# A change to a kernel

A Trainium2 kernel in Tile. Each change is traced through the code before it is run; then its result is given, and at the end why.

## The inputs

From the reference program:

~~~python
D_MODEL = 1024
BATCH = 1
SEQ = 128
DEPTH = 1
DEC_BATCH = 1
DEC_SEQ = 1024
PAST_LEN = 128
GRID_W = 64
HEAD_DIM = 64
D_A = D_MODEL
N_HEADS_A = D_A // HEAD_DIM
D_B = D_MODEL // 2
POOL_WINDOWS = (2, 4, 8, 16)
POOL_GROUPS = 4
POOL_GROUP_DIM = D_B // POOL_GROUPS
LORA_W = 64
LORA_A = 64
LORA_G = 128
D_FF = 2816
N_MOD = 9
SHIFT_W = 3 * D_A + 2 * LORA_W + 2 * LORA_A + LORA_G
MIX_IN = SHIFT_W + D_B + 2 * D_MODEL
ALPHA = (2 * DEPTH) ** 0.25
BETA = (8 * DEPTH) ** -0.25
LN_EPS = 1e-5
GN_EPS = 64e-5
kernel_name = 'hybrid_rwkv7_pool_diffusion_step'
_drawn_inputs = setup_inputs
def setup_inputs(seed: int = 0) -> dict:
    key = jax.random.key(seed)
    ks = jax.random.split(key, 32)
    f32 = jnp.float32
    nrm = lambda k, shape, scale: jax.random.normal(k, shape, f32) * scale
    return {
        'x_prompt': nrm(ks[0], (BATCH, SEQ, D_MODEL), 1.0),
        'x_sample': nrm(ks[1], (DEC_BATCH, DEC_SEQ, D_MODEL), 1.0),
        'c': nrm(ks[2], (DEC_BATCH, D_MODEL), 1.0),
        'state_rwkv': nrm(ks[3], (DEC_BATCH, DEPTH, 2, N_HEADS_A, HEAD_DIM, HEAD_DIM), 0.5),
        'c_ctx': nrm(ks[4], (D_MODEL,), 1.0),
        'w_mod': nrm(ks[5], (DEPTH, D_MODEL, N_MOD * D_MODEL), D_MODEL ** -0.5),
        'b_mod': nrm(ks[6], (DEPTH, N_MOD * D_MODEL), 0.01),
        'ln_g': 1.0 + nrm(ks[7], (DEPTH, 3, D_MODEL), 0.05),
        'ln_b': nrm(ks[8], (DEPTH, 3, D_MODEL), 0.02),
        'ffn_in': nrm(ks[9], (DEPTH, 2, D_MODEL, 2 * D_FF), D_MODEL ** -0.5),
        'ffn_out': nrm(ks[10], (DEPTH, 2, D_FF, D_MODEL), BETA * D_FF ** -0.5),
        'w_mix_in': nrm(ks[11], (DEPTH, D_MODEL, MIX_IN), D_MODEL ** -0.5),
        'mu_shift': jax.random.uniform(ks[12], (DEPTH, SHIFT_W), f32),
        'w0': nrm(ks[13], (DEPTH, 2, D_A), 0.5),
        'w_up': nrm(ks[14], (DEPTH, 2, LORA_W, D_A), LORA_W ** -0.5),
        'a0': nrm(ks[15], (DEPTH, 2, D_A), 0.5),
        'a_up': nrm(ks[16], (DEPTH, 2, LORA_A, D_A), LORA_A ** -0.5),
        'g_up': nrm(ks[17], (DEPTH, LORA_G, D_A), LORA_G ** -0.5),
        'k_k': 0.85 + nrm(ks[18], (DEPTH, D_A), 0.05),
        'k_a': 1.0 + nrm(ks[19], (DEPTH, D_A), 0.05),
        'r_k': nrm(ks[20], (DEPTH, N_HEADS_A, HEAD_DIM), 0.1),
        'lnx_g': 1.0 + nrm(ks[21], (DEPTH, D_A), 0.05),
        'lnx_b': nrm(ks[22], (DEPTH, D_A), 0.02),
        'w_o_rwkv': nrm(ks[23], (DEPTH, D_A, D_MODEL), BETA * D_A ** -0.5),
        'w_pool': nrm(ks[24], (DEPTH, POOL_GROUPS, POOL_GROUP_DIM, POOL_GROUP_DIM), POOL_GROUP_DIM ** -0.5),
        'pool_scale': 1.0 + nrm(ks[25], (DEPTH, D_B), 0.05),
        'w_o_pool': nrm(ks[26], (DEPTH, D_B, D_MODEL), BETA * D_B ** -0.5),
        'w_out': nrm(ks[27], (DEPTH, D_MODEL, D_MODEL), BETA * D_MODEL ** -0.5),
    }
def setup_inputs(seed=0):
    import zlib
    import numpy as np
    out = dict(_drawn_inputs(seed))
    spreads = {}
    factors = {'state_rwkv': 8.0, 'b_mod': 3.043, 'lnx_g': 25.742, 'lnx_b': 64.0, 'pool_scale': 8.0}
    for name, (base, spread) in spreads.items():
        noise = np.random.default_rng([zlib.crc32(name.encode()), seed]).standard_normal(out[name].shape)
        drawn = base * np.exp(spread * noise) if base else spread * noise
        out[name] = __import__('jax').numpy.asarray(drawn.astype(out[name].dtype))
    for name, factor in factors.items():
        out[name] = (out[name] * factor).astype(out[name].dtype)
    return out
~~~

## The kernel

This version passes the check below. Parts that the changes do not touch are left out, as marked.

~~~python
import math
from contextlib import ExitStack
import concourse.bass as bass
import concourse.tile as tile
from concourse import mybir
from concourse._compat import with_exitstack
F32 = mybir.dt.float32
F32R = mybir.dt.float32r
AF = mybir.ActivationFunctionType
ALU = mybir.AluOpType
AX = mybir.AxisListType
PSUM = bass.MemoryType.PSUM
DRAM = bass.MemoryType.DRAM
P = 128
TAIL = 4
MODS = 3
EARLY = 8
AHEAD = 60
SPREAD = (7, 7, 6, 6, 0)
PWGAP = 4
GAP = 3
HOLD = (lambda l, q: l[0], lambda l, q: q[0], lambda l, q: q[1])
LAG = 3
GAPR = 2
PER = 1
TENG = "pv"
EW = 128 + 1040
D = 1024
KT = 8
T = 1152
TC = 128
BN = 384
PADW = 1300
NB = 3
CH = 64
NCHUNK = T // CH
NFF = 22
H = 16
NP = 8
NSHIFT = 27
ALPHA = 2.0 ** 0.25
LN_EPS = 1e-5
GN_EPS = 64e-5
CDEC = math.exp(-0.5)
SEGS = {0: ((0, 128, 0), (128, 384, 1)), 1: ((0, 384, 1),), 2: ((0, 384, 1),)}
WINDOWS = (2, 4, 8, 16)
PO = {}
# ... lines 48 to 52 left out
NPAR = _o
@with_exitstack
def tile_step(ctx: ExitStack, tc: tile.TileContext, I: dict, O: dict):
    nc = tc.nc
    V, A, G, S, PE = nc.vector, nc.scalar, nc.gpsimd, nc.sync, nc.tensor
    cpool = ctx.enter_context(tc.tile_pool(name="cpool", bufs=1))
    dram = ctx.enter_context(tc.tile_pool(name="scr", bufs=1, space=DRAM))
    par = cpool.tile([P, NPAR], F32, name="par")
    S.dma_start(par, I["par"])
    cst = cpool.tile([P, 3, P], F32, name="cst")
    S.dma_start(cst, I["cst"])
    ident, ones, bd = cst[:, 0, :], cst[:, 1, :], cst[:, 2, :]
    eps_ln = cpool.tile([P, 1], F32, name="eps_ln")
    G.memset(eps_ln, LN_EPS)
    half = cpool.tile([P, 8], F32, name="half")
    G.memset(half, -0.5)
    lna = cpool.tile([P, 2, 16], F32, name="lna")
    for i, nm in enumerate(("ln_g", "ln_b")):
        V.tensor_scalar(lna[:, i, :], par[:, PO[nm]:PO[nm] + 16], ALPHA, None, ALU.mult)
    lnh = cpool.tile([P, 2, 2, 8, 2], F32, name="lnh")
    mod = cpool.tile([P, 72, 2], F32, name="mod")
    hb0 = cpool.tile([P, 32], F32, name="hb0")
    V.tensor_scalar(hb0, par[:, PO["w0"]:PO["w0"] + 32], 0.5, None, ALU.mult)
    oka = cpool.tile([P, 8], F32, name="oka")
    V.tensor_scalar(oka, par[:, PO["k_a"]:PO["k_a"] + 8], -1.0, 1.0, ALU.mult, ALU.add)
    def pcol(name, i):
        return par[:, PO[name] + i:PO[name] + i + 1]
    def mcol(i, kt, seg):
        return mod[:, i * 8 + kt, seg:seg + 1]
    x1_d = [dram.tile([P, KT, BN], F32, name=f"x1_{b}") for b in range(NB)]
    ak_d = [[dram.tile([6, P, NP, 256], F32, name=f"ak_{d}_{b}") for b in range(NB)] for d in range(2)]
    vt_d = [dram.tile([BN, D], F32, name=f"vt_{b}") for b in range(NB)]
    bon_d = [[dram.tile([P, 4, BN], F32, name=f"bon_{h}_{b}") for b in range(NB)] for h in range(2)]
    gab_d = [[dram.tile([P, 2, BN], F32, name=f"gab_{n}_{b}") for b in range(NB)] for n in range(8)]
    y_d = [[[dram.tile([P, 512], F32, name=f"y_{d}_{hb}_{t}") for t in range(9)] for hb in range(2)] for d in range(2)]
    yn_d = [[dram.tile([P, 4, BN], F32, name=f"yn_{hb}_{b}") for b in range(NB)] for hb in range(2)]
    qd_d = [[[dram.tile([2, 4, 6, 2, 32, 32], F32, name=f"qd_{d}_{hb}_{b}") for b in range(NB)] for hb in range(2)] for d in range(2)]
    nd_d = [[[dram.tile([32, 4, 6, 2, 32], F32, name=f"nd_{d}_{hb}_{b}") for b in range(NB)] for hb in range(2)] for d in range(2)]
    wi_d = [dram.tile([P, 16, 64], F32, name=f"wi_{u}") for u in range(18)]
    h2_d = [[dram.tile([P, KT, BN], F32, name=f"h2_{b}_{i}") for i in range(2)] for b in range(NB)]
    u_d = [dram.tile([P, T], F32, name=f"u_{g}") for g in range(4)]
    pin_d = [dram.tile([P, T], F32, name=f"pin_{g}") for g in range(4)]
    dn_d = [dram.tile([P, T], F32, name=f"dn_{i}") for i in range(4)]
    gd_d = dram.tile([P, T], F32, name="gd_d")
    class Weights:
        def __init__(self, pool, units, look=1, raw=2, hl=3, eng="pv", more=None):
            self.more = more
            self.pool, self.units, self.look, self.raw, self.hl, self.eng = pool, units, look, raw, hl, eng
            self.got = []
        def get(self, i, look=None):
            look = self.look if look is None else look
            while len(self.got) < min(len(self.units), i + 1 + look):
                j = len(self.got)
                src, w = self.units[j]
                r = self.pool.tile([P, D], F32, name="wr", tag="wr", bufs=self.raw)
                pl = self.more if self.more is not None and j % 4 > 1 else self.pool
                S.dma_start(r[:, :w], src)
                h = pl.tile([P, D], F32R, name="wh", tag="wh", bufs=self.hl)
                l = pl.tile([P, D], F32R, name="wl", tag="wl", bufs=self.hl)
# ... lines 112 to 115 left out
            return self.got[i]
    def mm3(ps, pairs, first=True, last=True):
        n = len(pairs)
        for k, (wh, wl, xh, xl) in enumerate(pairs):
            PE.matmul(ps, wh, xh, start=first and k == 0, stop=False)
            PE.matmul(ps, wh, xl, start=False, stop=False)
            PE.matmul(ps, wl, xh, start=False, stop=last and k == n - 1)
    def w3(w, kt):
        return w[:, kt * P:(kt + 1) * P]
    def split(t, hb, lb, kt, eng):
        A.copy(hb[:, kt, :], t)
        eng.tensor_tensor(lb[:, kt, :], t, hb[:, kt, :].bitcast(F32), ALU.subtract)
    class Norm:
        def __init__(self, b, acc, li, pl, psum, nt, hs=None, dst=None, per=1, last=False):
            self.b, self.acc, self.li, self.pl, self.psum, self.nt, self.hs, self.dst, self.per, self.last = b, acc, li, pl, psum, nt, hs, dst, per, last
        def t(self, nm):
            return self.pl.tile([P, BN], F32, name=nm, tag="t", bufs=self.nt)
# ... lines 133 to 146 left out
        def run(self):
            b, acc, li = self.b, self.acc, self.li
            yield
            mp = self.psum.tile([P, 512], F32, name="lnm", tag="aux")
# ... lines 151 to 168 left out
            vp = self.psum.tile([P, 512], F32, name="lnv", tag="aux")
            for i in range(3):
                PE.matmul(vp[:, i:i + 1], sq[0][:, i * P:(i + 1) * P], ones[:, 0:1], start=True, stop=True, skip_group_check=True)
            vr = cpool.tile([P, 3], F32, name="lnvr", tag="lnvr", bufs=2)
# ... lines 173 to 179 left out
            rp = self.psum.tile([P, 512], F32, name="lnr", tag="aux")
# ... lines 181 to 221 left out
    def tick():
        for e in list(pending):
            if next(e[1], "end") == "end":
                pending.remove(e)
    def need(b):
        while any(e[0] == b for e in pending):
            tick()
    def start(nm):
        pending.append((nm.b, nm.run()))
        next(pending[-1][1])
    def ffn(which, hs, accs, W, pl, tpl, psum, gate_i, norm, nt, hook=None, order_b=(0, 1, 2), lead=None, h1=None):
        gs = {}
        def gtiles(j, bs):
            t = [pl.tile([P, EW], F32R, name=nm, tag=nm, bufs=3) for nm in ("gh", "gl")]
            for b in bs:
                gs[j, b] = t
        def gate(j, b, pg, pu):
            sg = tpl.tile([P, BN], F32, name="sg", tag="t", bufs=nt)
            A.activation(sg, pg[:, :BN], AF.Silu)
            lastv[0] = V.tensor_tensor(sg, sg, pu[:, :BN], ALU.mult)
            sl = slice(b * BN, (b + 1) * BN)
            A.copy(gs[j, b][0][:, sl], sg)
            G.tensor_tensor(gs[j, b][1][:, sl], sg, gs[j, b][0][:, sl].bitcast(F32), ALU.subtract)
        def gu(j, a, c, b):
            if hs is not h1:
                need(b)
            pp = [psum.tile([P, 512], F32, name="pg", tag="mm") for _ in range(2)]
            for w, ps in zip((a, c), pp):
                gemm(ps, w, hs, b)
                tick()
            gate(j, b, *pp)
        def out(js, ws, b, nm=None):
            sl = slice(b * BN, (b + 1) * BN)
            for n in range(8):
                po = psum.tile([P, 512], F32, name="po", tag="mm")
                mm3(po[:, :BN], [(w3(w[0], n), w3(w[1], n), gs[j, b][0][:, sl], gs[j, b][1][:, sl]) for j, w in zip(js, ws)])
                for s0, s1, g in SEGS[b]:
                    lastv[0] = V.scalar_tensor_tensor(accs[b][:, n, s0:s1], po[:, s0:s1], modh[:, gate_i // 4, n, g:g + 1],
                                           accs[b][:, n, s0:s1], ALU.mult, ALU.add)
                if nm is not None:
                    nm.add(n)
                if n % 4 == 3:
                    tick()
        M = NFF - TAIL
# ... lines 266 to 330 left out
        W.eng = TENG
# ... lines 332 to 335 left out
    mod1 = cpool.tile([P, 8, 2], F32, name="mod1")
    modh = cpool.tile([P, 3, 8, 2], F32, name="modh")
    def modulation(silc, wms, i):
        part = cpool.tile([P, 8, 2, 2], F32, name="mpart", tag="mpart", bufs=2)
# ... lines 340 to 360 left out
    def pool(name, bufs=1, side="left", psum=False):
        kw = dict(space=PSUM) if psum else dict(side=side)
        return tc.tile_pool(name=name, bufs=bufs, reuse_waits="tile", **kw)
    def gemm(ps, w, hs, b, nk=KT, off=0):
        mm3(ps[:, :BN], [(w3(w[0], off + k), w3(w[1], off + k), hs[b][0][:, k, :], hs[b][1][:, k, :]) for k in range(nk)])
    class Shift:
        def __init__(self, pads, spl, psum):
            self.pads, self.spl, self.psum, self.n = pads, spl, psum, 0
        def begin(self, w):
            pad = self.pads[self.n % len(self.pads)]
            self.n += 1
            return w, pad, pad[:, 195:195 + 1040].rearrange("p (r c) -> p r c", c=65)
        def proj(self, it, b, hs):
            w, pad, grid = it
            ps = self.psum.tile([P, 512], F32, name="pm", tag="mm")
            gemm(ps, w, hs, b)
            if b == 0:
                A.copy(pad[:, 1:129], ps[:, 0:128])
                A.copy(grid[:, 0:4, 0:64], ps[:, 128:384].rearrange("p (r c) -> p r c", c=64))
            else:
                r0 = 4 + (b - 1) * 6
                A.copy(grid[:, r0:r0 + 6, 0:64], ps[:, :BN].rearrange("p (r c) -> p r c", c=64))
        def load(self, it, tag, bufs):
            w, pad, grid = it
            sh = self.spl.tile([P, EW], F32R, name="sh", tag=tag, bufs=bufs).bitcast(F32)
            S.dma_start(sh[0::2, 0:128], pad[0::2, 0:128])
            S.dma_start(sh[1::2, 0:128], pad[1::2, 2:130])
            for j, o in enumerate((-1, 1, -65, 65)):
                S.dma_start(sh[j::4, 128:], pad[j::4, 195 + o:195 + o + 1040])
            return sh
        def end(self, it, c, out, sh):
            w, pad, grid = it
            mu = pcol("mu", c)
            s3 = sh[:, 128:].rearrange("p (r c) -> p r c", c=65)[:, :, 0:64]
            o3 = out[:, TC:].rearrange("p (r c) -> p r c", c=64)
            G.tensor_tensor(sh[:, 0:128], sh[:, 0:128], pad[:, 1:129], ALU.subtract)
            G.tensor_tensor(s3, s3, grid[:, :, 0:64], ALU.subtract)
            V.scalar_tensor_tensor(out[:, 0:TC], sh[:, 0:128], mu, pad[:, 1:129], ALU.mult, ALU.add)
            V.scalar_tensor_tensor(o3, s3, mu, grid[:, :, 0:64], ALU.mult, ALU.add)
    PCst = cpool.tile([P, 2, NCHUNK, NP], F32, name="PCst")
# ... lines 401 to 405 left out
    def hblocks(nm):
        return [[(hpB if b else hpA).tile([P, KT, BN], F32R, name=f"{nm}{k}{b}", tag="hb") for k in "hl"] for b in range(NB)]
    with pool("facc") as facc, pool("f1w", side="right") as wmore, pool("f1p", 6, psum=True) as psum, pool("f1a", 2, psum=True) as paux:
        accs = [facc.tile([P, KT, BN], F32, name=f"acc{b}") for b in range(NB)]
        hs = hblocks("h1")
        W = Weights(wpool, [(I["ffn_in"][0, 0, i], D) for i in range(2)], look=2, raw=2, hl=2, eng="vpv", more=wmore)
        fm = slab.tile([P, 3 * PADW], F32, name="fm", tag="slab")
        silc = fm[:, 0:2 * D].rearrange("p (s d) -> p s d", s=2)
        wms = [fm[:, 2 * D + i * 512:2 * D + i * 512 + 512] for i in range(3)]
        with pool("st") as sp:
            cc = sp.tile([P, KT, 2], F32, name="cc")
            S.dma_start(cc, I["ccT"])
            A.activation(cc, cc, AF.Silu)
            m01 = sp.tile([P, 8, 2, 2], F32, name="m01")
            lead = [[psum.tile([P, 512], F32, name="pg", tag="mm") for _ in range(2)] for b in range(NB)]
            def mods01(kt):
                w1 = sp.tile([P, KT, P], F32, name="w1", tag="w1", bufs=6)
# ... lines 423 to 427 left out
                w0 = sp.tile([P, D], F32, name="w0", tag="w1", bufs=6)
# ... lines 429 to 432 left out
                pm = paux.tile([P, 2], F32, name="pmod", tag="aux")
                for k in range(KT):
                    PE.matmul(pm, w1[:, k, :], cc[:, k, :], start=(k == 0), stop=(k == KT - 1), skip_group_check=True)
                for s in range(2):
                    jk = sp.tile([P, D], F32, name="jk", tag="jk", bufs=1)
# ... lines 438 to 440 left out
                for b in range(NB):
                    t = sp.tile([P, BN], F32, name="hf", tag="hf", bufs=4)
# ... lines 443 to 458 left out
        with pool("f1") as fp:
            hs2 = hblocks("h2")
            def mods():
                for i in range(2, 9):
                    yield from modulation(silc, wms, i)
            mg = mods()
            def hook():
                with tc.issue_after(lastv[0].ins):
                    for _ in range(MODS):
                        next(mg, None)
            mix = I["w_mix"]
            for _ in ffn(0, hs, accs, W, fp, fp, psum, 2, lambda b: Norm(b, accs[b], 0, fp, paux, 6, hs2[b], x1_d[b], 4 if b == 2 else PER), 6, hook, lead=lead, h1=hs):
                hs = hs2
                slot = slab.tile([P, 3 * PADW], F32, name="pads", tag="slab")
# ... lines 473 to 479 left out
                def pin0(b):
                    ps = psum.tile([P, 512], F32, name="pm", tag="mm")
                    gemm(ps, W.get(d0 + 3), hs, b)
                    tick()
                    t = fp.tile([P, BN], F32, name="pin", tag="t", bufs=6)
                    A.copy(t, ps[:, :BN])
                    S.dma_start(pin_d[0][:, b * BN:(b + 1) * BN], t)
# ... lines 487 to 501 left out
                for u, nm in ((2, "g"), (0, "w"), (1, "a")):
                    t = fp.tile([P, EW], F32R, name=f"d{nm}", tag="gh", bufs=3).bitcast(F32)
# ... lines 504 to 510 left out
                    else:
                        th = fp.tile([P, EW], F32R, name="th", tag="gh", bufs=3)[:, 0:T]
                        tl = fp.tile([P, EW], F32R, name="tl", tag="gl", bufs=3)[:, 0:T]
# ... lines 514 to 519 left out
    with pool("mp", 4, psum=True) as psum, pool("ma", 2, psum=True) as paux, \
# ... lines 521 to 525 left out
        W = Weights(wpool, units, look=1, raw=2, hl=2)
        with pool("m1") as pl:
            shift = Shift(pads[:2], pl, psum)
            rkv0 = [pl.tile([P, T], F32, name="rkv", tag="rkv", bufs=4)]
# ... lines 530 to 534 left out
            for i, nm in enumerate(("w", "a")):
                dn[nm] = [mpool.tile([P, T], F32R, name=f"{nm}d{d}") for d in range(2)]
                for d in range(2):
                    S.dma_start(dn[nm][d].bitcast(F32), dn_d[2 * i + d])
            for p in range(NP):
                rkv = []
                for i in range(3):
                    t = rkv0.pop() if rkv0 else pl.tile([P, T], F32, name="rkv", tag="rkv", bufs=4)
# ... lines 543 to 551 left out
                lwh = pl.tile([P, 4, P], F32R, name="lwh", tag="lwh", bufs=1)
                lwl = pl.tile([P, 4, P], F32R, name="lwl", tag="lwl", bufs=1)
                V.tensor_copy(lwh, lw)
                V.tensor_tensor(lwl, lw, lwh.bitcast(F32), ALU.subtract)
                kkf = pl.tile([P, T], F32, name="kkf", tag="kkf", bufs=1)
                A.activation(kkf, rkv[1], AF.Copy, scale=pcol("k_k", p))
                sq = pl.tile([P, T], F32, name="sq", tag="sq", bufs=1)
                A.activation(sq, kkf, AF.Square)
                for b in range(NB):
                    sl = slice(b * BN, (b + 1) * BN)
                    ps = paux.tile([P, 512], F32, name="pn", tag="aux")
# ... lines 563 to 565 left out
                for b in range(NB):
# ... lines 567 to 569 left out
                    def tmp(nm, bufs=1, w=BN):
                        return pl.tile([P, w], F32, name=nm, tag=nm, bufs=bufs)
# ... lines 572 to 576 left out
                    ps = paux.tile([P, 512], F32, name="pb", tag="aux")
# ... lines 578 to 580 left out
                    ps = paux.tile([P, 512], F32, name="pv", tag="aux")
# ... lines 582 to 586 left out
                    pq = [psQ.tile([P, 6, 64], F32, name="pq", tag="q") for e in range(2)]
                    th = {}
                    for i, nm in enumerate(("w", "a")):
                        for d in range(2):
                            dsl = slice(d * 64, d * 64 + 64)
                            ps = paux.tile([P, 512], F32, name="pl", tag="aux")
# ... lines 593 to 599 left out
                    for d in range(2):
                        F = tmp("F", 2)
# ... lines 602 to 606 left out
                        Pt = pl.tile([P, 6, 65], F32, name="Pt", tag=f"Pt{d}", bufs=1)
# ... lines 608 to 619 left out
                        ak = pl.tile([P, 6, 256], F32, name="ak", tag="ak", bufs=2)
# ... lines 621 to 634 left out
                    Qs = pl.tile([P, 6, 2, 64], F32, name="Qs", tag="Qs", bufs=1)
# ... lines 636 to 644 left out
            for g in range(1, 4):
                pin = pl.tile([P, EW], F32R, name="pin", tag="sh", bufs=2).bitcast(F32)
                for b in range(NB):
                    ps = psum.tile([P, 512], F32, name="pm", tag="mm")
# ... lines 649 to 658 left out
        def chunk0(u, d):
            j = u % 9
            if d == 0 or j == 0:
                return 2 * j
            return 18 - 2 * j
        Wb = [sv.tile([P, 32, 64], F32, name="Wb0")]
        G.memset(Wb[0], 0.0)
        def solve(i, pps):
            def t4(nm):
                return sv.tile([P, 32, 32], F32, name=nm, tag="sv", bufs=4)
            Gq, Gt, Nt = t4("Gq"), t4("Gt"), sv.tile([P, 32, 32], F32, name="Nt")
            for k in range(2):
                u = 2 * i + k
                for d in range(2):
                    c0 = chunk0(u, d)
                    cb, cc, hb = c0 // 6, c0 % 6, u // 9
                    for hf in range(2):
                        p0 = d * 64 + hf * 32 + k * 16
                        S.dma_start((Gt if d else Gq)[p0:p0 + 16], qd_d[d][hb][cb][hf][:, cc:cc + 2].rearrange("a c e s t -> a (c e) (s t)"))
                    r0 = 96 * d
                    S.dma_start(Nt[r0:r0 + 32, k * 16:k * 16 + 16].rearrange("s (a n) t -> s a (n t)", a=4),
                                nd_d[d][hb][cb][:, :, cc:cc + 2].rearrange("s a c e t -> s a (c e t)"))
            A.copy(Gq[64:128], Gt[64:128].rearrange("p s t -> p t s"))
            Wd, pr = t4("Wd"), t4("pr")
            S.dma_start(Wd, I["id32"])
            for k in range(31):
                o = pr[:, 0:k + 1, k + 1:32]
                V.tensor_tensor(o, Wd[:, 0:k + 1, k].unsqueeze(2).broadcast_to([P, k + 1, 31 - k]),
                                Gq[:, k, k + 1:32].unsqueeze(1).broadcast_to([P, k + 1, 31 - k]), ALU.mult)
                V.tensor_tensor(Wd[:, 0:k + 1, k + 1:32], Wd[:, 0:k + 1, k + 1:32], o, ALU.subtract)
            ed = dram.tile([2, 2, 32, 32, 32], F32, name="ed", tag="ed", bufs=2)
            S.dma_start(ed.rearrange("d b n i t -> (d b n) i t"), Wd)
            W = Wb[0]
            Dx = t4("Dx")
            for b in range(2):
                S.dma_start(W[32 * b:32 * b + 32, :, 32 * b:32 * b + 32], ed[0, b].rearrange("n i t -> i n t"))
                S.dma_start(Dx[64 + 32 * b:96 + 32 * b], ed[1, b].rearrange("n i t -> i n t"))
            DT = t4("DT")
            V.transpose(DT[0:32], W[0:32, :, 0:32])
            for b in range(2):
                r = slice(64 + 32 * b, 96 + 32 * b)
                V.transpose(W[r, :, 32 * b:32 * b + 32], Dx[r])
            Mt = t4("Mt")
            def ph(jobs, k, after):
                pm = pps.tile([P, 16, 32], F32, name="ph", tag=TAGP[0])
                with ExitStack() as es:
                    if after is not None:
                        es.enter_context(tc.issue_after(after.ins))
                    for n in range(16 * k, 16 * k + 16):
                        for o, x, y in jobs(n):
                            PE.matmul(pm[o, n % 16, :], x, y, start=True, stop=True)
                return pm
            for k in range(2):
                ks = slice(16 * k, 16 * k + 16)
                after = yield
                pm = ph(lambda n: ((slice(32, 64), Nt[0:32, n, :], DT[0:32, n, :]), (slice(64, 96), Nt[96:128, n, :], Dx[96:128, n, :])), k, after)
                A.copy(Mt[32:64, ks], pm[32:64])
                A.copy(Mt[64:96, ks], pm[64:96])
                after = yield
                pm = ph(lambda n: ((slice(0, 32), Mt[32:64, n, :], W[32:64, n, 32:64]), (slice(96, 128), Mt[64:96, n, :], W[64:96, n, 0:32])), k, after)
                A.mul(W[0:32, ks, 32:64], pm[0:32], -1.0)
                A.mul(W[96:128, ks, 0:32], pm[96:128], -1.0)
                S.dma_start(wi_d[2 * i + k], W[:, ks])
        def solve_all(i, pps):
            g = solve(i, pps)
            next(g)
            for _ in range(4):
                advance(g)
        def advance(g, v=None):
            try:
                g.send(v)
                return True
            except StopIteration:
                return False
        TAGP = ["aux"]
        s0 = svctx.enter_context(pool("s0"))
        sc = s0.tile([P, 256], F32, name="sc")
        S.dma_start(sc, I["smask"])
        vus = [[s0.tile([P, 2, 8, 64], F32, name=f"vu{d}_{i}") for i in range(2)] for d in range(2)]
        for t in vus[0] + vus[1]:
            G.memset(t, 0.0)
        with pool("m2") as pl:
            solve_all(0, paux)
            for n in range(EARLY):
                for b in (2, 1, 0):
                    ps = psum.tile([P, 512], F32, name="pm", tag="mm")
                    gemm(ps, W.get(27 + n), hs, b)
                    ga = s0.tile([P, 8, 64], F32, name="ga", tag="Xs", bufs=2).rearrange("p h v -> p (h v)")[:, :BN]
                    A.activation(ga, ps[:, :BN], AF.Sigmoid)
                    S.dma_start(gab_d[n][b][:, 0, :], ga)
            for g, w in enumerate(WINDOWS):
                hw = w // 2
                base = (hw, TC + 3 * hw)
                invc = pl.tile([P, T], F32, name="invc", tag="invc", bufs=1)
                S.dma_start(invc, I["invc"][g].unsqueeze(0).broadcast_to([P, T]))
                pp = pl.tile([P, T + 32], F32, name="pp", tag="pp", bufs=1)
# ... lines 755 to 760 left out
                while st < w:
                    n -= st
                    dst = pl.tile([P, T + 32], F32, name="ws", tag="ws", bufs=2)
# ... lines 764 to 781 left out
    BO = (1, 0, 2)
    GW = Weights(wpool, gunits, look=1, raw=2, hl=2, eng="p")
    def steps3(ps, trip):
        n = len(trip)
        for k, (wh, wl, xh, xl) in enumerate(trip):
            PE.matmul(ps, wh, xh, start=k == 0, stop=False)
            yield
            PE.matmul(ps, wh, xl, start=False, stop=False)
            yield
            PE.matmul(ps, wl, xh, start=False, stop=k == n - 1)
            yield
    def filler(psG):
        u = 0
        def nextw():
            nonlocal u
            u += 1
            return GW.get(u - 1)
        for b in range(NB):
            sl = slice(b * BN, (b + 1) * BN)
            hh = hs[0]
            if b:
                hh = [hpA.tile([P, KT, BN], F32R, name="hg", tag="hb") for k in range(2)]
                for k in range(2):
                    S.dma_start(hh[k].bitcast(F32), h2_d[b][k])
            if b:
                for n in (6, 7):
                    yield from back(*prev, n)
            u2 = [sg.tile([P, 4, BN], F32R, name="u2", tag=f"u2{k}", bufs=1) for k in range(2)]
            gts = {}
            def proj(n):
                w = nextw()
                ps = psG.tile([P, 512], F32, name="pm", tag="mm")
                yield from steps3(ps[:, :BN], [(w3(w[0], i), w3(w[1], i), hh[0][:, i, :], hh[1][:, i, :]) for i in range(KT)])
                gts[n] = sg.tile([P, BN], F32, name="gt", tag="gt", bufs=3)
                A.activation(gts[n], ps[:, :BN], AF.Sigmoid)
            def back(b, u2, gts, n):
                w = nextw()
                ps = psG.tile([P, 512], F32, name="pb", tag="mm")
                yield from steps3(ps[:, :BN], [(w3(w[0], i), w3(w[1], i), u2[0][:, i, :], u2[1][:, i, :]) for i in range(4)])
                gt = gts.pop(n)
                V.tensor_tensor(gt, gt, ps[:, :BN], ALU.mult)
                S.dma_start(gab_d[n][b][:, 1, :], gt)
            wp = nextw()
            first = proj(0)
            next(first)
            yield
            for g in range(4):
                uf = sg.tile([P, BN], F32, name="uf", tag="uf", bufs=2)
                S.dma_start(uf, u_d[g][:, sl])
                uh, ul = [sg.tile([P, BN], F32R, name="us", tag=f"us{k}", bufs=1) for k in range(2)]
                A.copy(uh, uf)
                G.tensor_tensor(ul, uf, uh.bitcast(F32), ALU.subtract)
                for _ in range(PWGAP):
                    next(first)
                    yield
                ps = psG.tile([P, 512], F32, name="pw", tag="mm")
                yield from steps3(ps[:, :BN], [(w3(wp[0], g), w3(wp[1], g), uh, ul)])
                t = sg.tile([P, BN], F32, name="ut", tag="uf", bufs=2)
                A.activation(t, ps[:, :BN], AF.Copy, scale=pcol("pool_scale", g))
                split(t, u2[0], u2[1], g, G)
            yield from first
            for n in range(1, 8):
                yield from proj(n)
                if n < 7:
                    yield from back(b, u2, gts, n - 1)
            prev = (b, u2, gts)
        for n in (6, 7):
            yield from back(*prev, n)
    with pool("s1") as pl, pool("spa", 2, psum=True) as psA, pool("spx", 2, psum=True) as psX, \
            pool("spg", 2, psum=True) as psG, pool("spm", 2, psum=True) as psM:
        maskLM = [sc[:, 0:128], sc[:, 128:256]]
        TAGP[0] = "m"
        states = {}
        for q in range(2):
            for d in range(2):
                states[q, d] = (pl.tile([P, 4, 64], F32, name=f"Sc{q}{d}"), states[0, d][1] if q else pl.tile([P, 4, P], F32, name=f"Sb{d}"))
        base = [(0, (0, 1)), (0, (1, 0))] + [(1, (2 + i, 17 - i)) for i in range(16)]
        steps = [(hb, q, cs) for hb in range(2) for q, cs in base]
        XR = ((0, 64), (64, 128))
        YR = ((64, 128), (0, 64))
        def init_ctx(hb):
            for d in range(2):
                Sc, Sb = states[0, d]
                G.memset(Sc, 0.0)
                G.memset(Sb, 0.0)
                S.dma_start(states[1, d][0], I["state"][d][:, 4 * hb:4 * hb + 4])
        def init_lat():
            for d in range(2):
                Sc, Sb = states[1, d]
                A.copy(Sb[0:64, :, 0:64], Sc[0:64])
                A.copy(Sb[64:128, :, 64:128], Sc[64:128])
        ctxs = {}
        def slot(d, s):
            return s % 2 if d == 0 else 1 - s % 2
        def load(u):
            hb, q, cs = steps[2 * u]
            c = ctxs[u] = {"ak": {}, "LM": {}, "KBT": {}}
            for d in range(2):
                c0 = cs[d] // 2 * 2
                vh = slice(64, 128) if d == 0 else slice(0, 64)
                r0 = (c0 % 6) * 64
                S.dma_start(vus[d][u % 2][vh].rearrange("p k h v -> p k (h v)"),
                            vt_d[c0 // 6][r0:r0 + 128, 512 * hb:512 * hb + 512].rearrange("(k t) c -> t k c", k=2))
            c["W"] = pl.tile([P, 4, 2, 2, 64], F32, name="W", tag="W", bufs=2)
            S.dma_start(c["W"].rearrange("p a k e t -> p (a k e) t"), wi_d[u])
        def pre(s):
            u = s // 2
            if s % 2 == 0:
                load(u)
            hb, q, cs = steps[s]
            c = ctxs[u]
            c["ak"][s] = []
            for d in range(2):
                ak = s0.tile([P, 4, 256], F32, name=f"ak{d}", tag=f"ak{d}", bufs=3)
                S.dma_start(ak, ak_d[d][cs[d] // 6][cs[d] % 6, :, 4 * hb:4 * hb + 4])
                c["ak"][s].append(ak)
            c["LM"][s], c["KBT"][s] = {}, {}
        def pre_lm(s, d, e):
            c = ctxs[s // 2]
            ak = c["ak"][s][d]
            if e == 0:
                c["LM"][s][d] = pl.tile([P, 4, 2, P], F32, name=f"LM{d}", tag=f"LM{d}", bufs=2)
            mk = maskLM[d].unsqueeze(1).broadcast_to([P, 4, P])
            es = slice(e * 64, e * 64 + 64)
            pa = psA.tile([P, 4, P], F32, name="pa", tag="pa")
            for i in range(4):
                PE.matmul(pa[:, i, :], ak[es, i, 128:256], ak[es, i, 0:128], start=True, stop=True)
            V.tensor_tensor(c["LM"][s][d][:, :, e, :], pa, mk, ALU.mult)
        def pre_kb(s, d):
            c = ctxs[s // 2]
            pt = psM.tile([P, 4, P], F32, name="pt", tag="m")
            for i in range(4):
                PE.transpose(pt[:, i, :], c["ak"][s][d][:, i, 128:256], ident)
            t = c["KBT"][s][d] = pl.tile([P, 4, P], F32, name=f"KBT{d}", tag=f"KBT{d}", bufs=2)
            A.copy(t, pt)
        def main(s):
            u = s // 2
            hb, q, cs = steps[s]
            c = ctxs[u]
            m = [slot(0, s), slot(1, s)]
            W = [c["W"][:, :, m[d]] for d in range(2)]
            vu = [vus[d][u % 2][:, m[d]] for d in range(2)]
            ak = c["ak"].pop(s)
            LM, KBT = c["LM"].pop(s), c["KBT"].pop(s)
            Xs = s0.tile([P, 8, 64], F32, name="Xs", tag="Xs", bufs=2)
            if s % 2 == 0:
                c["yt"] = pl.tile([P, 2, 8, 64], F32, name="yt", tag="yt", bufs=1)
            yt = c["yt"]
            xys = [psX.tile([P, 8, 64], F32, name="xy", tag="xy") for d in range(2)]
            for d in range(2):
                Sb = states[q, d][1]
                for i in range(4):
                    PE.matmul(xys[d][:, 2 * i:2 * i + 2, :], ak[d][:, i, 0:128], Sb[:, i, :], start=(i == 0), stop=False, skip_group_check=True)
            for h in range(8):
                for d in range(2):
                    x0, x1 = XR[d]
                    y0, y1 = YR[d]
                    last = PE.matmul(xys[d][x0:x1, h, :], LM[d][y0:y1, h // 2, h % 2, x0:x1], vu[d][y0:y1, h, :], start=False, stop=True, skip_group_check=True)
            between(s, 0, last)
            for d in range(2):
                x0, x1 = XR[d]
                A.copy(Xs[x0:x1], xys[d][x0:x1])
            for h in range(8):
                for d in range(2):
                    x0, x1 = XR[d]
                    last = PE.matmul(xys[d][x0:x1, h, :], W[d][x0:x1, h // 2, h % 2, :], Xs[x0:x1, h, :], start=True, stop=True, skip_group_check=True)
            between(s, 1, last)
            for d in range(2):
                x0, x1 = XR[d]
                A.mul(vu[d][x0:x1], xys[d][x0:x1], -1.0)
            for d in range(2):
                Sc, Sb = states[q, d]
                sp = psM.tile([P, 4, 64], F32, name="sp", tag="m")
                for h in range(8):
                    e = slice((h % 2) * 64, (h % 2) * 64 + 64)
                    PE.matmul(sp[e, h // 2, :], KBT[d][:, h // 2, e], vu[d][:, h, :], start=True, stop=True)
                V.tensor_tensor(Sc, Sc, sp, ALU.add)
                G.tensor_tensor(Sc, Sc, PCst[:, d, cs[d], 4 * hb:4 * hb + 4].unsqueeze(2).broadcast_to([P, 4, 64]), ALU.mult)
                A.copy(Sb[0:64, :, 0:64], Sc[0:64])
                A.copy(Sb[64:128, :, 64:128], Sc[64:128])
            for h in range(8):
                for d in range(2):
                    y0, y1 = YR[d]
                    last = PE.matmul(xys[d][y0:y1, h, :], LM[d][:, h // 2, h % 2, y0:y1], vu[d][:, h, :], start=False, stop=True, skip_group_check=True)
            for d in range(2):
                y0, y1 = YR[d]
                A.copy(yt[y0:y1, m[d]], xys[d][y0:y1])
                if s % 2 == 1 and other(cs[d] // 2, d) <= s % 18:
                    yy = direct[hb, cs[d] // 2, d] = gn.tile([P, 8, 64], F32, name="y", tag=f"y{1 if cs[d] > 1 else d}", bufs=2)
                    for k in range(2):
                        S.dma_start(yy[64 * k:64 * k + 64], yt[y0:y1, k])
                elif s % 2 == 1:
                    S.dma_start(y_d[d][hb][cs[d] // 2].rearrange("(k t) c -> t k c", k=2), yt[y0:y1].rearrange("p k h v -> p k (h v)"))
            if s % 2 == 1:
                ctxs.pop(u)
            return last
        def other(tt, d):
            if tt == 0:
                return 1
            return 19 - 2 * tt if d == 0 else 2 * tt + 1
        direct, backs = {}, []
        def group_norm(hb, tt):
            y0, y1 = None, None
            for d in range(2):
                y = direct.pop((hb, tt, d), None)
                if y is None:
                    y0 = gn.tile([P, 8, 64], F32, name="y", tag="y0", bufs=2)
                    S.dma_start(y0, y_d[d][hb][tt].rearrange("t (h v) -> t h v", h=8))
                elif y1 is None:
                    y1 = y
                else:
                    y0 = y
            bb = gn.tile([P, 4, P], F32, name="bb", tag="bb", bufs=2)
            sl = slice((tt % 3) * P, (tt % 3) * P + P)
            S.dma_start(bb, bon_d[hb][tt // 3][:, :, sl])
            G.tensor_tensor(y0, y0, y1, ALU.add)
            mu = gn.tile([P, 8], F32, name="gmu", tag="gmu", bufs=2)
            V.tensor_reduce(mu, y0, AX.X, ALU.add)
            V.tensor_scalar(mu, mu, 1.0 / 64, None, ALU.mult)
            G.tensor_tensor(y0, y0, mu.unsqueeze(2).broadcast_to([P, 8, 64]), ALU.subtract)
            A.activation(y1, y0, AF.Square)
            vr = gn.tile([P, 8], F32, name="gvr", tag="gvr", bufs=2)
            V.tensor_reduce(vr, y1, AX.X, ALU.add)
            V.tensor_scalar(vr, vr, 1.0 / 64, GN_EPS, ALU.mult, ALU.add)
            G.tensor_tensor(vr, vr, half, ALU.pow)
            G.tensor_tensor(y0, y0, vr.unsqueeze(2).broadcast_to([P, 8, 64]), ALU.mult)
            def back(ps, tag):
                pt = ps.tile([P, 4, P], F32, name="pt", tag=tag)
                for k in range(4):
                    PE.transpose(pt[:, k, :], y0[:, 2 * k:2 * k + 2, :].rearrange("p h v -> p (h v)"), ident)
                yo = gn.tile([P, 4, P], F32, name="yo", tag="yo", bufs=1)
                for k in range(4):
                    kt = 4 * hb + k
                    A.activation(yo[:, k, :], pt[:, k, :], AF.Identity, bias=pcol("lnx_b", kt), scale=pcol("lnx_g", kt))
                G.tensor_tensor(yo, yo, bb, ALU.add)
                S.dma_start(yn_d[hb][tt // 3][:, :, sl], yo)
            backs.append(back)
# ... lines 1019 to 1022 left out
        for s in range(2):
            for d in range(2 - s):
                pre_lm(s, d, 0)
                pre_lm(s, d, 1)
                pre_kb(s, d)
        fl = filler(psG)
        sols = [(2, solve(1, psM))]
        next(sols[0][1])
        quota = [3 * (12 + 8 * 36) - AHEAD, sum(SPREAD) * n]
        def fill(k):
            m = math.ceil(quota[0] * SPREAD[k] / quota[1]) if quota[1] else 0
            quota[1] -= SPREAD[k]
            quota[0] -= m
            with tc.issue_after(after[0].ins):
                for _ in range(m):
                    next(fl, None)
        def sol(s):
            if sols and s >= sols[0][0]:
                if not advance(sols[0][1], after[0]):
                    sols.pop(0)
        after = [None]
        def between(s, k, last):
            after[0] = last
            if s + 1 < n:
                pre_lm(s + 1, 1, k)
            fill(k)
            sol(s)
        for _ in range(AHEAD):
            next(fl, None)
        with ExitStack():
            for s in range(n):
                if s == 18:
                    init_ctx(1)
                if s % 18 == 2:
                    init_lat()
# ... lines 1058 to 1060 left out
                if s + 2 < n:
                    pre(s + 2)
                    pre_lm(s + 2, 0, 0)
                fill(2)
                sol(s)
                if s + 2 < n:
                    pre_lm(s + 2, 0, 1)
# ... lines 1068 to 1071 left out
                fill(4)
                if s % 4 == 2 and s // 4 + 2 < 9:
                    g = solve(s // 4 + 2, psM)
                    next(g)
                    sols.append((s + LAG, g))
                while backs:
                    backs.pop(0)(psM, "m")
                hb, j = s // 18, s % 18
                if j == 1:
                    for d in range(2):
                        S.dma_start(O["st"][d][:, 4 * hb:4 * hb + 4], states[0, d][0])
# ... lines 1083 to 1090 left out
    with pool("e2") as fp, pool("et") as et, pool("e1", 9) as bpool, pool("ep", 6, psum=True) as psum, pool("ea", 2, psum=True) as paux:
        def blk(nm, dt=F32R):
            return bpool.tile([P, KT, BN], dt, name=nm, tag="blk")
# ... lines 1094 to 1098 left out
        W = Weights(wpool, pun, look=2, raw=2, hl=2, eng="pv", more=wmore)
        def row(tag):
            return fp.tile([P, EW], F32R, name=tag, tag=tag, bufs=3)
        def nextw():
            gu[0] += 1
            return W.get(gu[0] - 1)
        def yg(b):
# ... lines 1106 to 1113 left out
            for kt in range(KT):
# ... lines 1115 to 1119 left out
                ps = psum.tile([P, 512], F32, name="pm", tag="mm")
# ... lines 1121 to 1123 left out
        def w_o(b, at=None, mid=None):
            ms[b] = mh, ml = blk("mh"), blk("ml")
            for n in range(8):
# ... lines 1127 to 1133 left out
                ps = psum.tile([P, 512], F32, name="pm", tag="mm")
                gemm(ps, nextw(), ys, b)
                t = et.tile([P, BN], F32, name="mt", tag="mt", bufs=2)
# ... lines 1137 to 1140 left out
        def w_out(b):
# ... lines 1142 to 1145 left out
            for n in range(8):
                ps = psum.tile([P, 512], F32, name="pm", tag="mm")
# ... lines 1148 to 1164 left out
        W.eng = "pvv"
# ... lines 1166 to 1222 left out
    st = q["state_rwkv"][0, 0].reshape(2, NP, 2, 64, 64)
# ... lines 1224 to 1229 left out
_OUTS = {"yT": (NB, P, KT, BN), "st": (2, P, NP, 64)}
def _results(np, r):
    y = r["yT"].transpose(0, 3, 2, 1).reshape(T, D)
    st = r["st"].reshape(2, 2, 64, NP, 64).transpose(0, 3, 1, 4, 2).reshape(1, 1, 2, H, 64, 64)
    c = np.ascontiguousarray
    return c(y[:TC].reshape(1, TC, D)), c(y[TC:].reshape(1, T - TC, D)), c(st)
def kernel(**inputs):
    import numpy as np
    import concourse.bacc as bacc
    from concourse.bass_utils import run_bass_kernel_spmd
    arrays = _layout(np, inputs)
    nc = bacc.Bacc("TRN2", target_bir_lowering=False, num_devices=1)
    ins = {k: nc.dram_tensor("in_" + k, v.shape, mybir.dt.from_np(v.dtype), kind="ExternalInput").ap() for k, v in arrays.items()}
    outs = {k: nc.dram_tensor("out_" + k, s, F32, kind="ExternalOutput").ap() for k, s in _OUTS.items()}
    with tile.TileContext(nc, schedule_with_timeline_sim=True) as tc:
        tile_step(tc, ins, outs)
    r = run_bass_kernel_spmd(nc, [{"in_" + k: v for k, v in arrays.items()}], core_ids=[0])
    return _results(np, {k: r.results[0]["out_" + k] for k in _OUTS})
~~~

## The check

Each version is built for the chip and then run in the instruction-level simulator with its race detector on. The run must end, and the outputs must be finite and agree with the reference within bounds. A version can fail by a data race, a semaphore race, a deadlock, NaN or inf, wrong values, a read of memory that it has not written, or a refusal by the build. The simulator fills memory that was never written with NaN and refuses most reads of bytes that still belong to an earlier tile. Tile gives a tile its slot at its first write; tiles of one tag take their slots in the order in which the code first writes them, while other ready work may be reordered; a deadlock over slots is found when the kernel is built.

## Change 1, to the kernel above

~~~diff
--- before.py
+++ after.py
@@ -854,22 +854,15 @@
         states = {}
         for q in range(2):
             for d in range(2):
-                states[q, d] = (pl.tile([P, 4, 64], F32, name=f"Sc{q}{d}"), states[0, d][1] if q else pl.tile([P, 4, P], F32, name=f"Sb{d}"))
+                states[q, d] = pl.tile([P, 4, 64], F32, name=f"Sc{q}{d}")
         base = [(0, (0, 1)), (0, (1, 0))] + [(1, (2 + i, 17 - i)) for i in range(16)]
         steps = [(hb, q, cs) for hb in range(2) for q, cs in base]
         XR = ((0, 64), (64, 128))
         YR = ((64, 128), (0, 64))
         def init_ctx(hb):
             for d in range(2):
-                Sc, Sb = states[0, d]
-                G.memset(Sc, 0.0)
-                G.memset(Sb, 0.0)
-                S.dma_start(states[1, d][0], I["state"][d][:, 4 * hb:4 * hb + 4])
-        def init_lat():
-            for d in range(2):
-                Sc, Sb = states[1, d]
-                A.copy(Sb[0:64, :, 0:64], Sc[0:64])
-                A.copy(Sb[64:128, :, 64:128], Sc[64:128])
+                G.memset(states[0, d], 0.0)
+                S.dma_start(states[1, d], I["state"][d][:, 4 * hb:4 * hb + 4])
         ctxs = {}
         def slot(d, s):
             return s % 2 if d == 0 else 1 - s % 2
@@ -896,17 +889,18 @@
                 S.dma_start(ak, ak_d[d][cs[d] // 6][cs[d] % 6, :, 4 * hb:4 * hb + 4])
                 c["ak"][s].append(ak)
             c["LM"][s], c["KBT"][s] = {}, {}
-        def pre_lm(s, d, e):
+        def pre_lm(s, d):
             c = ctxs[s // 2]
             ak = c["ak"][s][d]
-            if e == 0:
-                c["LM"][s][d] = pl.tile([P, 4, 2, P], F32, name=f"LM{d}", tag=f"LM{d}", bufs=2)
+            LM = c["LM"][s][d] = pl.tile([P, 4, 2, P], F32, name=f"LM{d}", tag=f"LM{d}", bufs=2)
             mk = maskLM[d].unsqueeze(1).broadcast_to([P, 4, P])
-            es = slice(e * 64, e * 64 + 64)
-            pa = psA.tile([P, 4, P], F32, name="pa", tag="pa")
+            pa = [psA.tile([P, 4, P], F32, name="pa", tag="pa") for e in range(2)]
             for i in range(4):
-                PE.matmul(pa[:, i, :], ak[es, i, 128:256], ak[es, i, 0:128], start=True, stop=True)
-            V.tensor_tensor(c["LM"][s][d][:, :, e, :], pa, mk, ALU.mult)
+                for e in range(2):
+                    es = slice(e * 64, e * 64 + 64)
+                    PE.matmul(pa[e][:, i, :], ak[es, i, 128:256], ak[es, i, 0:128], start=True, stop=True)
+            for e in range(2):
+                V.tensor_tensor(LM[:, :, e, :], pa[e], mk, ALU.mult)
         def pre_kb(s, d):
             c = ctxs[s // 2]
             pt = psM.tile([P, 4, P], F32, name="pt", tag="m")
@@ -928,10 +922,13 @@
                 c["yt"] = pl.tile([P, 2, 8, 64], F32, name="yt", tag="yt", bufs=1)
             yt = c["yt"]
             xys = [psX.tile([P, 8, 64], F32, name="xy", tag="xy") for d in range(2)]
-            for d in range(2):
-                Sb = states[q, d][1]
+            for g in range(2):
                 for i in range(4):
-                    PE.matmul(xys[d][:, 2 * i:2 * i + 2, :], ak[d][:, i, 0:128], Sb[:, i, :], start=(i == 0), stop=False, skip_group_check=True)
+                    for d in range(2):
+                        e = (g + d) % 2
+                        es = slice(e * 64, e * 64 + 64)
+                        PE.matmul(xys[d][:, 2 * i + e, :], ak[d][es, i, 0:128], states[q, d][es, i, :], start=(g == 0 and i == 0), stop=False,
+                                  skip_group_check=True)
             for h in range(8):
                 for d in range(2):
                     x0, x1 = XR[d]
@@ -950,15 +947,13 @@
                 x0, x1 = XR[d]
                 A.mul(vu[d][x0:x1], xys[d][x0:x1], -1.0)
             for d in range(2):
-                Sc, Sb = states[q, d]
+                Sc = states[q, d]
                 sp = psM.tile([P, 4, 64], F32, name="sp", tag="m")
                 for h in range(8):
                     e = slice((h % 2) * 64, (h % 2) * 64 + 64)
                     PE.matmul(sp[e, h // 2, :], KBT[d][:, h // 2, e], vu[d][:, h, :], start=True, stop=True)
                 V.tensor_tensor(Sc, Sc, sp, ALU.add)
-                G.tensor_tensor(Sc, Sc, PCst[:, d, cs[d], 4 * hb:4 * hb + 4].unsqueeze(2).broadcast_to([P, 4, 64]), ALU.mult)
-                A.copy(Sb[0:64, :, 0:64], Sc[0:64])
-                A.copy(Sb[64:128, :, 64:128], Sc[64:128])
+                V.tensor_tensor(Sc, Sc, PCst[:, d, cs[d], 4 * hb:4 * hb + 4].unsqueeze(2).broadcast_to([P, 4, 64]), ALU.mult)
             for h in range(8):
                 for d in range(2):
                     y0, y1 = YR[d]
@@ -1022,8 +1017,7 @@
         pre(1)
         for s in range(2):
             for d in range(2 - s):
-                pre_lm(s, d, 0)
-                pre_lm(s, d, 1)
+                pre_lm(s, d)
                 pre_kb(s, d)
         fl = filler(psG)
         sols = [(2, solve(1, psM))]
@@ -1043,8 +1037,8 @@
         after = [None]
         def between(s, k, last):
             after[0] = last
-            if s + 1 < n:
-                pre_lm(s + 1, 1, k)
+            if s + 1 < n and k == 0:
+                pre_lm(s + 1, 1)
             fill(k)
             sol(s)
         for _ in range(AHEAD):
@@ -1053,18 +1047,14 @@
             for s in range(n):
                 if s == 18:
                     init_ctx(1)
-                if s % 18 == 2:
-                    init_lat()
                 after[0] = main(s)
                 if s + 1 < n:
                     pre_kb(s + 1, 1)
                 if s + 2 < n:
                     pre(s + 2)
-                    pre_lm(s + 2, 0, 0)
+                    pre_lm(s + 2, 0)
                 fill(2)
                 sol(s)
-                if s + 2 < n:
-                    pre_lm(s + 2, 0, 1)
                 fill(3)
                 sol(s)
                 if s + 2 < n:
@@ -1079,7 +1069,7 @@
                 hb, j = s // 18, s % 18
                 if j == 1:
                     for d in range(2):
-                        S.dma_start(O["st"][d][:, 4 * hb:4 * hb + 4], states[0, d][0])
+                        S.dma_start(O["st"][d][:, 4 * hb:4 * hb + 4], states[0, d])
                 for tt in range(9):
                     if (1 if tt == 0 else max(max(c, 19 - c) for c in (2 * tt, 2 * tt + 1))) == j:
                         group_norm(hb, tt)
~~~

### Trace

1. The hunks, in order.
- a. `states[q, d]` becomes one SBUF tile `Sc{q}{d}` [P,4,64]. The `Sb{d}` tiles, their memset and `init_lat` go.
- b. `pre_lm(s, d)` makes both halves in one call: two `pa` tiles (pool `spa`, tag `pa`, 2 slots), interleaved 64-row matmuls, two VectorE mask multiplies into `LM`.
- c. `main`: the opening matmuls into `xys[d]` (pool `spx`, tag `xy`, 2 slots) become 16 matmuls with 64-row operands reading `states[q, d]`; `start` only at `g == 0 and i == 0`.
- d. `main`: the decay multiply moves from GpSimd to VectorE; two ScalarE copies into `Sb` go.
- e. Prologue: one `pre_lm` call per (s, d).
- f. `between`: `pre_lm(s + 1, 1)` at `k == 0` only.
- g. Loop: the `init_lat` call goes; `pre_lm(s + 2, 0)` is called once.
- h. The state output DMA reads `states[0, d]`.

2. Names and first writes (a, h). Every printed use of `states` is updated: `init_ctx`, both places in `main`, the output DMA. The diff context shows `pre(1)` just before the prologue; the call `init_ctx(0)` is not printed and its signature is unchanged. `states[0, d]` is written by `G.memset(states[0, d], 0.0)` and read at s=0, 1 (18, 19 after `init_ctx(1)`). `states[1, d]` is written by the DMA from `I["state"]` and first read at s=2 (20). At s=18 the DMA overwrites `states[1, d]` after its last use at s=17. That is a plain tile dependency. The output DMA at j=1 reads `states[0, d]` after `main(1)` updated it. Each read has a writer under the same name.

3. Arithmetic of hunk c. Before, `Sb[:, i, :]` was block diagonal: rows 0:64 by columns 0:64 held `Sc[0:64]`, rows 64:128 by columns 64:128 held `Sc[64:128]`. So output column block `2*i + e` was `ak[es, i, 0:128].T @ Sc[es, i, :]`. The new line computes this product into `xys[d][:, 2 * i + e, :]`. Shapes: stationary [64,128], moving [64,64], output [128,64] fp32. Both operands start at partition `e*64`, and the output starts at 0. The shared `Sb` at s=2 was refilled from `states[1, d]`, which is now read directly. The values agree.

4. Written-bits in `xys[d]`. A tile is 8×64×4 = 2048 bytes, one full bank. The first matmul per tile has `start` set and writes 128 partitions, so it clears the bits of the whole bank on all four quadrants.
- g=0: d=0 writes blocks 0, 2, 4, 6 and d=1 writes 1, 3, 5, 7.
- g=1: d=0 writes 1, 3, 5, 7 and d=1 writes 0, 2, 4, 6.

Each block is written once onto clear bits and so overwrites. All bits are then set, as the later `start=False` matmuls need. No block is left unwritten.

5. Row tiles against banks in hunk c. The row tile follows the operands' start partition: e=0 is rows 0:64, e=1 is rows 64:128. The Trainium skill, PSUM — Partial Sum Buffer, states that different row tiles may not access one bank at the same time, that software has to synchronize them, and that two such writes into one bank × quadrant raised the collision error when measured. Tile gives two TensorE instructions queue order only. The issue sequence, as (bank, row tile):
- g=0, i=0..3: (xys0, rows 0), (xys1, rows 64), repeated four times.
- g=1, i=0: (xys0, rows 64), (xys1, rows 0), then three more such pairs.

Within one g each bank sees one row tile. Does each bank stay with one row tile across g? It does not. Instruction 7 (g=0, i=3, d=0) writes `xys[0][:, 6, :]` from rows 0:64. Instruction 8 writes `xys[1][:, 7, :]` from rows 64:128. Instruction 9 (g=1, i=0, d=0) writes `xys[0][:, 1, :]` from rows 64:128, and instruction 10 writes `xys[1][:, 0, :]` from rows 0:64. All write 128 partitions, so every quadrant is shared.

6. Does anything separate 7 from 9, or 8 from 10? The Trainium skill, TensorE: Matmul & The Clock Gate, states that matmuls start and end in program order, while matmuls on different row groups overlap with starts a few nanoseconds apart. Instruction 9 shares its row tile with 8, and 8 may start alongside 7. That 7 ends before 9 ends does not give that 7 ends before 9 starts. No semaphore lies between them: the operands of g=1 come from the same producers as those of g=0, so no wait on 7 arises. No full-row matmul and no other engine's access lies between them either. The pair is unguarded in both banks, from s=0 on.

7. The following, unchanged loop. It writes `xys[d][x0:x1, h, :]` with operands on `YR[d]`: d=0 uses rows 64:128, d=1 rows 0:64. These match the row tiles of g=1, so that boundary keeps one row tile per bank. The next group uses `XR[d]` rows but comes after `A.copy(Xs[x0:x1], xys[d][x0:x1])`, which puts a semaphore in between. In the old code the opening matmuls used all 128 rows, so half-row writes from two row tiles never met in one bank without such a wait. The g=0 to g=1 boundary is the first place where they do.

8. Hunk b. `pa[0]` always takes rows 0:64 and `pa[1]` rows 64:128. They are two live tiles of 4×128×4 = 2048 bytes, in two banks. Each matmul has `start=True` on its own 128 columns and nothing accumulates. Slots: both are taken per call and freed by the two VectorE multiplies of the same call, which depend on these matmuls, on the mask and on the `LM` slot. A reused bank waits for that read.

9. `LM` slots, 2 per tag. `LM0` for s+2 is written after `main(s)` and reuses the slot of s, whose last reader is the final matmul group of `main(s)`. `LM1` for s+1 is written in `between(s, 0)` and reuses the slot of s−1, already finished. Prologue: (0,0), (0,1), (1,0). At s=35 both guards skip. No cycle forms.

10. Hunk d. Two VectorE operations on `Sc` follow each other, and Tile inserts the wait. The second has two SBUF inputs, `Sc` and the `PCst` broadcast, both starting at partition 0, so the quadrant hang does not apply. With the `Sb` copies goes only the chain decay → copy → next matmul; the matmul now depends on the VectorE write of `Sc` directly. The update of `Sc` in step s waits for the opening matmuls' reads. SBUF use falls, and PSUM stays at 8 banks.

11. Weighing. Names, values, written-bits and slots close. The remaining fault is that of steps 5 and 6: `xys[0]` and `xys[1]` each receive writes from both row tiles two instructions apart with queue order only. It stands in the code of every step and is first met in `main(0)`. The uncertain point is whether the one matmul in between counts as ordering for the detector; the Trainium skill does not say. The forecast is a PSUM bank conflict reported as a data race.

Verdict before the run: it fails with a data race (chance of passing: 35 in 100).

### Result

The version failed with a data race.

~~~text
PsumBankConflict: PSUM bank conflict (core 0): PE WRITE(xy_14913) and the earlier PE WRITE(xy_14913) both use PSUM bank 2, partitions 0-31, and nothing orders them: the earlier instruction is PE instruction #8726 and engine PE is only synchronized with PE instructions through #8703. PSUM collision: two Tensor Engine matmuls from different row tiles (stationary operands at SBUF partitions 0 and 64, tiling mode 64x128) write the same PSUM bank quadrant (partitions 0-127 and 0-127) without ordering. The PE array runs different row tiles of one tiling mode concurrently; on trn2 this is NRT error 1004 (PSUM_COLLISION) at 4 or more fp32 columns per matmul and silently wrong sums at 1-2 columns.
Prior Instruction I-14921 :  PE Matmult out=[dt.float32@xy_14913_set+384:[[512, 128], [1, 64]]] in=[dt.float32@Sc00_14604_set+192:[[256, 64], [1, 64]], dt.float32@ak0_14616_set+768:[[1024, 64], [1, 128]]] start_tensor_calc=False stop_tensor_calc=False tile_size=(64, 128) tile_position=(0, 0) 
Current Instruction I-14923 :  PE Matmult out=[dt.float32@xy_14913_set+64:[[512, 128], [1, 64]]] in=[dt.float32@Sc00_14604_set+16384:[[256, 64], [1, 64]], dt.float32@ak0_14616_set+65536:[[1024, 64], [1, 128]]] start_tensor_calc=False stop_tensor_calc=False tile_size=(64, 128) tile_position=(64, 0) 
~~~

## Trying a fix

Steps 5 and 6 found this fault. The prior write at `xy_14913_set+384` is block 6 (`g=0, i=3, d=0`, SBUF partition 0); the current one at `+64` is block 1 (`g=1, i=0, d=0`, partition 64). Bank 2 needs a wait or an explicit drain between the two `g` passes, and so does `xys[1]`.

~~~diff
--- before.py
+++ after.py
@@ -924,4 +924,7 @@
             xys = [psX.tile([P, 8, 64], F32, name="xy", tag="xy") for d in range(2)]
             for g in range(2):
+                if g:
+                    for d in range(2):
+                        A.copy(Xs[:, d, 0:1], xys[d][:, 6 + d, 0:1])
                 for i in range(4):
                     for d in range(2):
~~~

ScalarE reads block `6 + d`, the last that pass 0 writes in bank `d`, over all 128 partitions. Tile orders two engines in one bank, so the read waits for pass 0 and pass 1 waits for the read. Afterwards each bank keeps one row tile up to the `Xs` copies, which overwrite both scratch columns. No slot or PSUM bank is added. The risk is bank tracking that is narrower than assumed, or a later hidden conflict; both seem less likely than a pass. Chance of passing: 82 in 100.

The patched version passed the check.

The run passed. It confirms that the two ScalarE reads order the two `g` passes in both `xys` banks; no chip run was made of the patched version. This cures the fault by a real wait, not by hiding it. Given up is the overlap of the passes within a bank, and the copied columns serve only that wait. All hunks stay, none proven alone. No other printed place needs the same mend.

## Why change 1 failed

The rule is that of the Trainium skill, PSUM — Partial Sum Buffer: different row tiles of one tiling mode must not write one bank × quadrant unordered. Before the change the opening matmuls used all 128 rows through the block-diagonal `Sb`, so they had no second row tile to meet. With 64 fp32 columns per matmul, the pair falls in the range of 4 or more columns for which that page reports error 1004 as measured.

The trace in hindsight. Steps 5 and 6 decided it and hold. The failing run settles the doubt of step 11: one matmul in between does not order the pair for the detector. The second pair, 8 against 10 in `xys[1]`, was not reported; the patched version guards both banks. Step 2 rested on the left-out `init_ctx(0)` call. The failing run stopped early, but the patched version keeps the lines of steps 3, 4 and 10 and passes, which agrees with them without testing any one alone.

To carry over. When a 128-row matmul is split into matmuls of 64 or 32 rows, list (bank, quadrants, operand start partition) in issue order across every loop boundary, and check that no bank × quadrant passes from one row tile to another of the same tiling mode on queue order alone; an intervening matmul to another bank does not order them.
